# Regrouped down projections, row-based staging of the brought-in operands, a split first-layer operand build, and a reworked output tail

A Trainium2 kernel in Tile, reviewed for correctness before it was run.

## The reference

~~~python
import math
import jax, jax.numpy as jnp
from jax import lax
import numpy as np
D_MODEL = 1024
BATCH = 1
SEQ = 1024
DEPTH = 2
N_META = 16
N_MIXERS = 2
N_A_LAYERS = (DEPTH + 1) // 2
N_B_LAYERS = DEPTH // 2
SC_WIDTH = 3
D_RNN = 1280
RG_BLOCKS = 10
RG_BLOCK_DIM = D_RNN // RG_BLOCKS
RG_CONV_WIDTH = 4
RG_C = 8.0
D_FF = 2816
FFN_CONV_WIDTH = 3
RMS_EPS = 1e-6
kernel_name = "hybrid_shortconv_rglru_convffn"
def rms_norm(x, g):
    xf = x.astype(jnp.float32)
    var = jnp.mean(xf * xf, axis=-1, keepdims=True)
    return (xf * lax.rsqrt(var + RMS_EPS) * g.astype(jnp.float32)).astype(x.dtype)
def causal_dwconv(x, w):
    k_width = w.shape[0]
    t_len = x.shape[1]
    xp = jnp.pad(x, ((0, 0), (k_width - 1, 0), (0, 0)))
    y = xp[:, 0:t_len] * w[0]
    for k in range(1, k_width):
        y = y + xp[:, k:k + t_len] * w[k]
    return y
def short_conv_mixer(x, w_in, conv_w, w_out):
    h = jnp.einsum('btd,de->bte', x, w_in)
    b_gate, c_gate, v = jnp.split(h, 3, axis=-1)
    u = causal_dwconv(c_gate * v, conv_w)
    return jnp.einsum('btd,de->bte', b_gate * u, w_out)
def _lin_rec_combine(left, right):
    a_l, b_l = left
    a_r, b_r = right
    return a_l * a_r, a_r * b_l + b_r
def rglru_block(x, w_in, conv_w, conv_b, w_gate_a, b_gate_a, w_gate_x, b_gate_x, lam, w_out):
    bsz, t_len, _ = x.shape
    h = jnp.einsum('btd,de->bte', x, w_in)
    g_branch, r_branch = jnp.split(h, 2, axis=-1)
    gate = jax.nn.gelu(g_branch, approximate=True)
    u = causal_dwconv(r_branch, conv_w) + conv_b
    ub = u.reshape(bsz, t_len, RG_BLOCKS, RG_BLOCK_DIM)
    r = jax.nn.sigmoid(jnp.einsum('btki,kij->btkj', ub, w_gate_a).reshape(bsz, t_len, D_RNN) + b_gate_a)
    i = jax.nn.sigmoid(jnp.einsum('btki,kij->btkj', ub, w_gate_x).reshape(bsz, t_len, D_RNN) + b_gate_x)
    log_a = -RG_C * r.astype(jnp.float32) * jax.nn.softplus(-lam.astype(jnp.float32))
    a = jnp.exp(log_a)
    mult = jnp.sqrt(-jnp.expm1(2.0 * log_a))
    b = mult * (i * u).astype(jnp.float32)
    _, hs = lax.associative_scan(_lin_rec_combine, (a, b), axis=1)
    y = hs.astype(x.dtype) * gate
    return jnp.einsum('bte,ed->btd', y, w_out)
def conv_gated_mlp(x, w_up, conv_w, w_down):
    h = jnp.einsum('btd,df->btf', x, w_up)
    h = causal_dwconv(h, conv_w)
    g, v = jnp.split(h, 2, axis=-1)
    return jnp.einsum('btf,fd->btd', jax.nn.silu(g) * v, w_down)
def setup_inputs(seed: int = 0) -> dict:
    key = jax.random.key(seed)
    ks = jax.random.split(key, 24)
    f32 = jnp.float32
    D = D_MODEL
    def nrm(k, shape, scale):
        return jax.random.normal(k, shape, f32) * scale
    x = jax.random.normal(ks[0], (BATCH, SEQ, D), f32)
    meta_tokens = nrm(ks[1], (N_META, D), 1.0)
    norm_mix_g = 1.0 + nrm(ks[2], (DEPTH, D), 0.01)
    norm_ffn_g = 1.0 + nrm(ks[3], (DEPTH, D), 0.01)
    final_norm_g = 1.0 + nrm(ks[4], (D,), 0.01)
    sc_w_in = nrm(ks[5], (N_A_LAYERS, D, 3 * D), D ** -0.5)
    sc_conv_w = nrm(ks[6], (N_A_LAYERS, SC_WIDTH, D), SC_WIDTH ** -0.5)
    sc_w_out = nrm(ks[7], (N_A_LAYERS, D, D), D ** -0.5)
    rg_w_in = nrm(ks[8], (N_B_LAYERS, D, 2 * D_RNN), D ** -0.5)
    rg_conv_w = nrm(ks[9], (N_B_LAYERS, RG_CONV_WIDTH, D_RNN), RG_CONV_WIDTH ** -0.5)
    rg_conv_b = nrm(ks[10], (N_B_LAYERS, D_RNN), 0.01)
    rg_w_gate_a = nrm(ks[11], (N_B_LAYERS, RG_BLOCKS, RG_BLOCK_DIM, RG_BLOCK_DIM), RG_BLOCK_DIM ** -0.5)
    rg_b_gate_a = nrm(ks[12], (N_B_LAYERS, D_RNN), 0.01)
    rg_w_gate_x = nrm(ks[13], (N_B_LAYERS, RG_BLOCKS, RG_BLOCK_DIM, RG_BLOCK_DIM), RG_BLOCK_DIM ** -0.5)
    rg_b_gate_x = nrm(ks[14], (N_B_LAYERS, D_RNN), 0.01)
    a_c = jax.random.uniform(ks[15], (N_B_LAYERS, D_RNN), f32, 0.9, 0.999)
    a_base = a_c ** (1.0 / RG_C)
    rg_lambda = jnp.log(a_base) - jnp.log1p(-a_base)
    rg_w_out = nrm(ks[16], (N_B_LAYERS, D_RNN, D), D_RNN ** -0.5)
    ffn_w_up = nrm(ks[17], (DEPTH, D, 2 * D_FF), D ** -0.5)
    ffn_conv_w = nrm(ks[18], (DEPTH, FFN_CONV_WIDTH, 2 * D_FF), FFN_CONV_WIDTH ** -0.5)
    ffn_w_down = nrm(ks[19], (DEPTH, D_FF, D), D_FF ** -0.5)
    return {"x": x, "meta_tokens": meta_tokens, "norm_mix_g": norm_mix_g,
            "norm_ffn_g": norm_ffn_g, "final_norm_g": final_norm_g,
            "sc_w_in": sc_w_in, "sc_conv_w": sc_conv_w, "sc_w_out": sc_w_out,
            "rg_w_in": rg_w_in, "rg_conv_w": rg_conv_w, "rg_conv_b": rg_conv_b,
            "rg_w_gate_a": rg_w_gate_a, "rg_b_gate_a": rg_b_gate_a,
            "rg_w_gate_x": rg_w_gate_x, "rg_b_gate_x": rg_b_gate_x,
            "rg_lambda": rg_lambda, "rg_w_out": rg_w_out,
            "ffn_w_up": ffn_w_up, "ffn_conv_w": ffn_conv_w, "ffn_w_down": ffn_w_down}
def reference(x, meta_tokens, norm_mix_g, norm_ffn_g, final_norm_g,
              sc_w_in, sc_conv_w, sc_w_out,
              rg_w_in, rg_conv_w, rg_conv_b, rg_w_gate_a, rg_b_gate_a,
              rg_w_gate_x, rg_b_gate_x, rg_lambda, rg_w_out,
              ffn_w_up, ffn_conv_w, ffn_w_down):
    bsz = x.shape[0]
    meta = jnp.broadcast_to(meta_tokens.astype(x.dtype)[None], (bsz, N_META, x.shape[-1]))
    h = jnp.concatenate([meta, x], axis=1)
    for layer in range(DEPTH):
        hn = rms_norm(h, norm_mix_g[layer])
        j = layer // N_MIXERS
        if layer % N_MIXERS == 0:
            mix = short_conv_mixer(hn, sc_w_in[j], sc_conv_w[j], sc_w_out[j])
        else:
            mix = rglru_block(hn, rg_w_in[j], rg_conv_w[j], rg_conv_b[j],
                              rg_w_gate_a[j], rg_b_gate_a[j], rg_w_gate_x[j], rg_b_gate_x[j],
                              rg_lambda[j], rg_w_out[j])
        h = h + mix
        h = h + conv_gated_mlp(rms_norm(h, norm_ffn_g[layer]), ffn_w_up[layer],
                               ffn_conv_w[layer], ffn_w_down[layer])
    out = rms_norm(h, final_norm_g)
    return out[:, N_META:]
_first_inputs = setup_inputs
def setup_inputs(seed=0):
    import zlib
    import numpy as np
    out = dict(_first_inputs(seed))
    spreads = {}
    factors = {}
    for name, (base, spread) in spreads.items():
        noise = np.random.default_rng([zlib.crc32(name.encode()), seed]).standard_normal(out[name].shape)
        drawn = base * np.exp(spread * noise) if base else spread * noise
        out[name] = __import__('jax').numpy.asarray(drawn.astype(out[name].dtype))
    for name, factor in factors.items():
        out[name] = (out[name] * factor).astype(out[name].dtype)
    return out
_narrow_inputs = setup_inputs
def setup_inputs(seed=0):
    out = dict(_narrow_inputs(seed))
    wider = {'norm_mix_g': 4.14,
     'norm_ffn_g': 8.22,
     'final_norm_g': 6.48,
     'rg_b_gate_a': 12.0,
     'rg_b_gate_x': 12.0}
    for name, times in wider.items():
        mean = out[name].mean()
        out[name] = (mean + times * (out[name] - mean)).astype(out[name].dtype)
    return out
_drawn_inputs = setup_inputs
def setup_inputs(seed=0):
    import zlib
    import numpy as np
    out = dict(_drawn_inputs(seed))
    spreads = {}
    factors = {'rg_b_gate_a': 7.842, 'rg_b_gate_x': 4.965}
    for name, (base, spread) in spreads.items():
        noise = np.random.default_rng([zlib.crc32(name.encode()), seed]).standard_normal(out[name].shape)
        drawn = base * np.exp(spread * noise) if base else spread * noise
        out[name] = __import__('jax').numpy.asarray(drawn.astype(out[name].dtype))
    for name, factor in factors.items():
        out[name] = (out[name] * factor).astype(out[name].dtype)
    return out
~~~

## The kernel before

This version passed the check below.

~~~python
from contextlib import ExitStack
import concourse.bass as bass
import concourse.tile as tile
from concourse import mybir
from concourse._compat import with_exitstack
FP32 = mybir.dt.float32
F32R = mybir.dt.float32r
AF = mybir.ActivationFunctionType
ALU = mybir.AluOpType
ENG = mybir.EngineType
P = 128
D = 1024
KD = D // P
N_META = 16
SEQ = 1024
T = SEQ + N_META
D_RNN = 1280
NR = D_RNN // P
D_FF = 2816
NF = D_FF // P
EPS = 1e-6
ALL = (0, 260)
TAIL = (8, 258)
OUT = (N_META, 256)
ORDER = (1, 2, 6, 5, 7, 4, 3)
NJ = KD // 2
SC_GROUPS = (4, 4)
RG_GROUPS = (6, 4)
FF_GROUPS = ((9, 9, 4), (9, 10, 3))
PLAIN = {("sc_w_in", 0): 2, ("ffn_w_up", 0): 1, ("rg_w_in", 0): 1, ("ffn_w_up", 1): 1}
LAST = ("ffn_w_down", 1, 2)
PIECE = 4
def sc_units():
    out = []
    for i in range(0, KD, 2):
        out += [("cv", i, KD + i, 2 * KD + i), ("cv", i + 1, KD + i + 1, 2 * KD + i + 1), ("b", i, i, i + 1)]
    return out
def rg_units():
    return [("rg", i, NR + i, i) for i in range(NR)]
def ff_units():
    return [("ff", i, i, NF + i) for i in range(NF)]
def unit_block(name, layer, m0, m1, plain):
    quads = [[(2 * j + 1, m0), (2 * j + 1, m1), (2 * j, m1), (2 * j, m0)] for j in range(NJ)]
    if plain:
        return (name, layer, [t for q in quads for t in q])
    return (name, layer, [q[i] for i in range(4) for q in quads])
def unit_order(u0, n):
    out = [(u0, 1)]
    for u in range(u0, n):
        out += [(u, p) for p in (2, 6, 5, 7)]
        if u < n - 1:
            out.append((u + 1, 1))
        out += [(u, p) for p in (4, 3)]
    return out
def down_block(name, layer, groups, g):
    k0, n = sum(groups[:g]), groups[g]
    ks = range(k0, k0 + n)
    if (name, layer, g) == LAST:
        return (name, layer, [(k, m) for m in range(KD) for k in ks])
    return (name, layer, [(k, m + i) for m in range(0, KD, 2) for k in ks for i in range(2)])
def stages():
    return [
        ("sc_w_in", 0, sc_units(), PLAIN["sc_w_in", 0], "sc_w_out", SC_GROUPS),
        ("ffn_w_up", 0, ff_units(), PLAIN["ffn_w_up", 0], "ffn_w_down", FF_GROUPS[0]),
        ("rg_w_in", 0, rg_units(), PLAIN["rg_w_in", 0], "rg_w_out", RG_GROUPS),
        ("ffn_w_up", 1, ff_units(), PLAIN["ffn_w_up", 1], "ffn_w_down", FF_GROUPS[1]),
    ]
def plan():
    out = []
    for name, layer, units, n_plain, down, groups in stages():
        out += [unit_block(name, layer, m0, m1, u < n_plain) for u, (_, _, m0, m1) in enumerate(units)]
        if name == "rg_w_in":
            out += [("gates", i, [None, None]) for i in range(NR)]
        for g in range(len(groups)):
            out.append(down_block(down, layer, groups, g))
    return out
def block_cols(b):
    return len(b[2]) * P
SMALL = {}
def _lay_out_small():
    at = 0
    for name, n in (
        ("g_mix0", KD), ("g_ffn0", KD), ("g_mix1", KD), ("g_ffn1", KD), ("g_fin", KD),
        ("sc_conv", 3 * KD), ("ff_conv0", 6 * NF), ("ff_conv1", 6 * NF), ("rg_conv", 4 * NR),
        ("rg_conv_b", NR), ("b_a", NR), ("b_x", NR), ("lam", NR),
    ):
        SMALL[name] = (at, n)
        at += n
    return at
N_SMALL = _lay_out_small()
@with_exitstack
def trunk_kernel(ctx: ExitStack, tc: tile.TileContext, xt: bass.AP, small: bass.AP, ws: bass.AP, out: bass.AP):
    nc = tc.nc
    keep = ctx.enter_context(tc.tile_pool(name="keep", bufs=1))
    wpool = ctx.enter_context(tc.tile_pool(name="wpool", bufs=2))
    xpool = ctx.enter_context(tc.tile_pool(name="xpool", bufs=28))
    rpool = ctx.enter_context(tc.tile_pool(name="rpool", bufs=9))
    dram = ctx.enter_context(tc.tile_pool(name="dram", bufs=1, space=bass.MemoryType.DRAM))
    psum = ctx.enter_context(tc.tile_pool(name="psum", bufs=4, space=bass.MemoryType.PSUM))
    ctx.enter_context(tc.manual_schedule(engines={ENG.PE}))
    def banks():
        return psum.tile([P, 2, 512], FP32, tag="ps", name="ps")
    def row(name, dtype=FP32):
        return rpool.tile([P, T], dtype, tag="row", name=name, padded_shape=[P, T + 4])
    def wide_row(name):
        return rpool.tile([P, T + 4], FP32, tag="row", name=name)
    def half(t, off, tok, s):
        a, n = tok
        return t[:, off + a:off + a + 4 * n].rearrange("p (b s n) -> p b s n", b=2, s=2)[:, :, s, :]
    def flat(t, n):
        return t[:, :2 * n].rearrange("p (b n) -> p b n", b=2)
    cv = keep.tile([P, N_SMALL], FP32, name="cv")
    nc.scalar.dma_start(cv, small)
    def col(name, i):
        at, n = SMALL[name]
        return cv[:, at + i:at + i + 1]
    ones = keep.tile([P, P], F32R, name="ones")
    nc.gpsimd.memset(ones.bitcast(FP32), 1.0 / D)
    eps = keep.tile([P, 1], FP32, name="eps")
    nc.gpsimd.memset(eps, EPS)
    rn = keep.tile([P, T], FP32, name="rn")
    sp8 = keep.tile([P, NR], FP32, name="sp8")
    nsp8 = keep.tile([P, NR], FP32, name="nsp8")
    def softplus_lam():
        with tc.tile_pool(name="lamp", bufs=1) as lp:
            at, n = SMALL["lam"]
            lam = cv[:, at:at + n]
            z = lp.tile([P, NR], FP32, name="z")
            w = lp.tile([P, NR], FP32, name="w")
            w2 = lp.tile([P, NR], FP32, name="w2")
            acc = lp.tile([P, NR], FP32, name="lacc")
            nc.vector.scalar_tensor_tensor(z, lam, -1.0, lam, op0=ALU.mult, op1=ALU.max)
            nc.scalar.activation(z, z, AF.Exp, scale=-1.0)
            nc.vector.tensor_scalar_add(w, z, 2.0)
            nc.vector.reciprocal(w, w)
            nc.vector.tensor_mul(w, w, z)
            nc.vector.tensor_mul(w2, w, w)
            nc.vector.tensor_scalar(acc, w2, 2.0 / 17.0, 2.0 / 15.0, op0=ALU.mult, op1=ALU.add)
            for d in (13.0, 11.0, 9.0, 7.0, 5.0, 3.0, 1.0):
                nc.vector.tensor_mul(acc, acc, w2)
                nc.vector.tensor_scalar_add(acc, acc, 2.0 / d)
            nc.vector.tensor_mul(acc, acc, w)
            nc.vector.tensor_scalar(w2, lam, -1.0, 0.0, op0=ALU.mult, op1=ALU.max)
            nc.vector.tensor_add(acc, acc, w2)
            nc.vector.tensor_scalar_mul(sp8, acc, 8.0)
            nc.vector.tensor_scalar_mul(nsp8, acc, -8.0)
    blocks = plan()
    offsets = [0]
    for b in blocks:
        offsets.append(offsets[-1] + P * block_cols(b))
    index = {}
    for q, b in enumerate(blocks):
        index.setdefault((b[0], b[1]), []).append(q)
    def block(q):
        return ws[offsets[q]:offsets[q + 1]].rearrange("(p n) -> p n", p=P)
    C = NJ * P
    def fetch(q, at, n):
        raw = wpool.tile([P, C], FP32, tag="wraw", name="wraw", bufs=5)
        nc.sync.dma_start(raw[:, :n], block(q)[:, at:at + n])
        return raw
    def split_weights(src, n):
        hi = wpool.tile([P, C], F32R, tag="whi", name="whi", bufs=6)
        lo = wpool.tile([P, C], F32R, tag="wlo", name="wlo", bufs=6)
        nc.scalar.copy(hi[:, :n], src)
        nc.vector.tensor_sub(lo[:, :n], src, hi[:, :n].bitcast(FP32))
        return hi, lo
    def staging(tag):
        return wpool.tile([P, T], FP32, tag=tag, name=tag, bufs=1)
    def plain_piece(q, at, n):
        state = {}
        def load():
            state["raw"] = fetch(q, at, n)
        return load, lambda: split_weights(state["raw"][:, :n], n)
    def raw_piece(q, at, n):
        state = {}
        def load():
            state["raw"] = wpool.tile([P, n], FP32, tag="wgate", name="wgate", bufs=2)
            nc.sync.dma_start(state["raw"], block(q)[:, at:at + n])
        return load, lambda: state["raw"]
    def unit_pieces(q):
        st = {}
        def load(p):
            if p == 1:
                st[11] = fetch(q, 3 * C, C)
                st["s13"] = staging("s13")
                nc.sync.dma_start(st["s13"][:, :2 * C], block(q)[:, 2 * C:4 * C])
                nc.gpsimd.dma_start(st["s13"][:, :2 * C], block(q)[:, C:3 * C], accum_op=ALU.add)
            elif p == 2:
                st[12] = fetch(q, 0, C)
            elif p == 4:
                st[22] = fetch(q, C, C)
        def make(p):
            if p == 6:
                s24 = st["s24"] = staging("s24")
                nc.vector.tensor_add(s24[:, :C], st["s13"][:, :C], st[11])
                nc.vector.tensor_add(s24[:, C:2 * C], s24[:, :C], st[12])
            src = {
                1: lambda: st[11], 2: lambda: st[12], 4: lambda: st[22],
                5: lambda: st["s13"][:, :C], 7: lambda: st["s13"][:, C:2 * C],
                6: lambda: st["s24"][:, :C], 3: lambda: st["s24"][:, C:2 * C],
            }[p]()
            return split_weights(src, C)
        return {p: (lambda p=p: load(p), lambda p=p: make(p)) for p in ORDER}
    program = []
    def step(pieces, fn):
        program.append((pieces, fn))
    def hook(fn):
        program.append((None, fn))
    def run():
        pieces = []
        for ps, _ in program:
            pieces += [p for p in ps or () if p not in pieces]
        made, state = {}, {"loaded": 0, "made": 0}
        def ahead(i, last, loads=9, makes=6):
            while state["loaded"] < min(max(i + loads, last + 1), len(pieces)):
                pieces[state["loaded"]][0]()
                state["loaded"] += 1
            while state["made"] < min(max(i + makes, last + 1), len(pieces)):
                p = pieces[state["made"]]
                made[p] = p[1]()
                state["made"] += 1
        for q, (ps, fn) in enumerate(program):
            if ps is None:
                fn()
                continue
            if ps:
                at = [pieces.index(p) for p in ps]
                ahead(min(at), max(at), *((3, 2) if min(at) < NJ else ()))
            fn(*[made[p] for p in ps])
    def square(h, m, tok, engine, sq=None):
        a, e = tok[0], tok[0] + 4 * tok[1]
        if m == 0:
            nc.scalar.activation(rn[:, a:e], h[:, a:e], AF.Square)
            return
        sq = row("sq") if sq is None else sq
        nc.scalar.activation(sq[:, a:e], h[:, a:e], AF.Square)
        engine.tensor_add(rn[:, a:e], rn[:, a:e], sq[:, a:e])
    def temp(dtype=FP32):
        return wpool.tile([P, 2 * ALL[1]], dtype, tag="tt", name="tt", bufs=3)
    def add_norm(tok, after=None):
        a0, n = tok
        for b in range(2):
            parts = {}
            a = a0 + 2 * n * b
            def first(a=a, parts=parts):
                ah, al = temp(F32R), temp(F32R)
                nc.scalar.copy(ah[:, :2 * n], rn[:, a:a + 2 * n])
                nc.vector.tensor_sub(al[:, :2 * n], rn[:, a:a + 2 * n], ah[:, :2 * n].bitcast(FP32))
                parts["x"] = ah, al
            def second(a=a, parts=parts):
                ps = banks()
                for s in range(2):
                    for q, x in enumerate(parts["x"]):
                        nc.tensor.matmul(ps[:, s, :n], lhsT=ones, rhs=x[:, s * n:(s + 1) * n], start=(q == 0), stop=(q == 1))
                r = rn[:, a:a + 2 * n]
                nc.scalar.activation(r.rearrange("p (s n) -> p s n", s=2), ps[:, :, :n], AF.Sqrt, bias=eps)
                nc.vector.reciprocal(r, r)
                if after is not None:
                    after(a, a + 2 * n)
            hook(first)
            step((), second)
    X = {}
    def split_x(src, n):
        t = xpool.tile([P, 4 * ALL[1]], F32R, tag="x", name="x")
        hi, lo = t[:, :2 * n], t[:, 2 * ALL[1]:2 * ALL[1] + 2 * n]
        nc.scalar.copy(flat(hi, n), src)
        nc.vector.tensor_sub(flat(lo, n), src, flat(hi, n).bitcast(FP32))
        return hi, lo
    def quarters(h0, h1, tok):
        return [half(h, 0, tok, s) for h in (h0, h1) for s in range(2)]
    def plain_operands(j, h0, h1, tok, gain):
        n = tok[1]
        for i, (p, b) in enumerate(zip((1, "12", 2, 3), quarters(h0, h1, tok))):
            g = col(gain, 2 * j + i // 2)
            t = xpool.tile([P, 4 * ALL[1]], F32R, tag="x", name="x")
            hi, lo = X[p, j] = t[:, :2 * n], t[:, 2 * ALL[1]:2 * ALL[1] + 2 * n]
            nc.scalar.activation(flat(hi, n), b, AF.Copy, scale=g)
            nc.vector.scalar_tensor_tensor(flat(lo, n), b, g, flat(hi, n).bitcast(FP32), op0=ALU.mult, op1=ALU.subtract)
    def apply_gain(j, h0, h1, tok, gain):
        a, e = tok[0], tok[0] + 4 * tok[1]
        for m, h in ((2 * j, h0), (2 * j + 1, h1)):
            nc.scalar.activation(h[:, a:e], h[:, a:e], AF.Copy, scale=col(gain, m))
    def sum_operands(j, h0, h1, tok):
        n = tok[1]
        b11, b12, b21, b22 = quarters(h0, h1, tok)
        t1, t2 = flat(temp(), n), flat(temp(), n)
        nc.vector.tensor_sub(t1, b11, b12)
        nc.vector.scalar_tensor_tensor(t2, t1, -1.0, b22, op0=ALU.mult, op1=ALU.subtract)
        X[6, j] = split_x(t2, n)
        X[5, j] = split_x(t1, n)
        t3 = flat(temp(), n)
        nc.vector.tensor_sub(t3, b22, b12)
        X[7, j] = split_x(t3, n)
        t4 = flat(temp(), n)
        nc.vector.scalar_tensor_tensor(t4, t2, -1.0, b21, op0=ALU.mult, op1=ALU.subtract)
        X[4, j] = split_x(t4, n)
    def up(name, layer, units, tok, n_plain, new_out, finish, between=lambda u: None, in_last=(), before_pair=lambda j: None, after_plain=lambda: None):
        a, n = tok
        bank, outs = {}, {}
        qs = index[name, layer]
        def plain_unit(u, j, w):
            for m, b in ((0, 0), (0, 1), (1, 0), (1, 1)):
                if j == 0:
                    bank[u, m, b] = banks()
                ps = bank[u, m, b]
                t = slice(b * n, (b + 1) * n)
                for s in range(2):
                    k = 0
                    for odd in range(2):
                        c = ((3, 0), (2, 1))[m][odd]
                        hi, lo = (x[:, c * P:(c + 1) * P] for x in w)
                        xh, xl = X[((1, "12"), (2, 3))[odd][s], j]
                        for wt, x in ((hi, xh), (hi, xl), (lo, xh)):
                            nc.tensor.matmul(
                                ps[:, s, :n], lhsT=wt, rhs=x[:, t],
                                start=(j == 0 and k == 0), stop=(j == NJ - 1 and k == 5),
                            )
                            k += 1
                if j == NJ - 1:
                    with tc.high_priority():
                        if u not in outs:
                            outs[u] = [new_out(u, 0), new_out(u, 1)]
                        to, off = outs[u][m]
                        to = to[:, off + a + 2 * b * n:off + a + 2 * (b + 1) * n].rearrange("p (s n) -> p s n", s=2)
                        nc.scalar.activation(to, ps[:, :, :n], AF.Copy, scale=(1.0, -1.0)[m])
                        del bank[u, m, b]
        def product(u, p, w):
            which = {1: "a", 6: "a", 7: "a", 4: "a", 2: "b", 5: "c", 3: "c"}[p]
            first, last = p in (1, 2, 5), p in (4, 2, 3)
            if first:
                bank[u, which] = banks()
            ps = bank[u, which]
            hi, lo = w
            for j in range(NJ):
                c = slice(j * P, (j + 1) * P)
                xh, xl = X[p, j]
                for b in range(2):
                    t = slice(b * n, (b + 1) * n)
                    for r, (wt, x) in enumerate(((hi, xh), (hi, xl), (lo, xh))):
                        nc.tensor.matmul(
                            ps[:, b, :n], lhsT=wt[:, c], rhs=x[:, t],
                            start=(first and j == 0 and r == 0), stop=(last and j == NJ - 1 and r == 2),
                            skip_group_check=True,
                        )
            with tc.high_priority():
                take(u, p)
        def take(u, p):
            def quarter(m, s):
                t, off = outs[u][m]
                return half(t, off, tok, s)
            ga, gb, gc = (bank[u, k][:, :, :n] if (u, k) in bank else None for k in "abc")
            if p == 1:
                outs[u] = [new_out(u, 0)]
                nc.scalar.copy(quarter(0, 0), ga)
            elif p == 2:
                nc.vector.tensor_add(quarter(0, 0), gb, quarter(0, 0))
            elif p == 6:
                nc.scalar.copy(quarter(0, 1), ga)
            elif p == 7:
                outs[u].append(new_out(u, 1))
                nc.scalar.copy(quarter(1, 1), ga)
                nc.vector.tensor_add(quarter(1, 1), gc, quarter(1, 1))
            elif p == 4:
                nc.scalar.copy(quarter(1, 0), ga)
            elif p == 3:
                nc.vector.tensor_add(quarter(0, 1), gc, quarter(0, 1))
        def finish_unit(u):
            for k in "abc":
                bank.pop((u, k), None)
            finish(u, *(t for t, _ in outs.pop(u)))
        for u in range(n_plain):
            for j in range(NJ):
                if u == 0:
                    hook(lambda j=j: before_pair(j))
                step((plain_piece(qs[u], j * C, C),), lambda w, u=u, j=j: plain_unit(u, j, w))
            if u == 0:
                hook(after_plain)
        pieces = {u: unit_pieces(qs[u]) for u in range(n_plain, len(units))}
        calls = list(in_last)
        for u, p in unit_order(n_plain, len(units)):
            step((pieces[u][p],), lambda w, u=u, p=p: product(u, p, w))
            if u == len(units) - 1 and calls:
                hook(calls.pop(0))
            if (u, p) == (n_plain, 6):
                yield
                for v in range(n_plain):
                    between(v)
                    hook(lambda v=v: finish_unit(v))
            if p == 3:
                between(u)
                hook(lambda u=u: finish_unit(u))
        for c in calls:
            hook(c)
    def down(name, layer, groups, zd, tok, residual, ready, at=lambda g, m: None):
        a, n = tok
        e = a + 4 * n
        z, h = {}, {}
        starts = [sum(groups[:g]) for g in range(len(groups) + 1)]
        def bring(k):
            s = staging(("s13", "s24")[k % 2])
            nc.gpsimd.dma_start(s[:, a:e], zd[k][:, a:e])
            hi = xpool.tile([P, 4 * ALL[1]], F32R, tag="x", name="zh")
            lo = xpool.tile([P, 4 * ALL[1]], F32R, tag="x", name="zl")
            nc.scalar.copy(hi[:, a:e], s[:, a:e])
            nc.vector.tensor_sub(lo[:, a:e], s[:, a:e], hi[:, a:e].bitcast(FP32))
            z[k] = hi, lo
        def bring_some(ks):
            return lambda: [bring(k) for k in ks]
        def products(ps, w, g, c):
            t = slice(a + c * n, a + (c + 1) * n)
            for i, (hi, lo, at_) in enumerate(w):
                zh, zl = z[starts[g] + i]
                k = slice(at_ * P, (at_ + 1) * P)
                for r, (wt, x) in enumerate(((hi, zh), (hi, zl), (lo, zh))):
                    nc.tensor.matmul(ps, lhsT=wt[:, k], rhs=x[:, t], start=(i == 0 and r == 0), stop=(i == len(w) - 1 and r == 2))
        ps_of = {}
        def pair(g, m, c, w):
            k1 = groups[g]
            for i in range(c, min(c + 2, k1)):
                zh, zl = z[starts[g] + i]
                for r in range(2):
                    k = slice((2 * (i - c) + r) * P, (2 * (i - c) + r + 1) * P)
                    for b in range(2):
                        if i == 0:
                            ps_of[r, b] = banks()
                        if i == k1 - 1 and g == b == 0:
                            h[m + r] = row("h")
                        ps = ps_of[r, b]
                        for s in range(2):
                            t = slice(a + (2 * b + s) * n, a + (2 * b + s + 1) * n)
                            for q, (wt, x) in enumerate(((0, zh), (0, zl), (1, zh))):
                                nc.tensor.matmul(
                                    ps[:, s, :n], lhsT=w[wt][:, k], rhs=x[:, t],
                                    start=(i == 0 and q == 0), stop=(i == k1 - 1 and q == 2),
                                )
                        if i == k1 - 1:
                            t = h[m + r][:, a + 2 * b * n:a + 2 * (b + 1) * n].rearrange("p (s n) -> p s n", s=2)
                            with tc.high_priority():
                                if g:
                                    nc.vector.tensor_add(t, ps[:, :, :n], t)
                                else:
                                    nc.scalar.copy(t, ps[:, :, :n])
                    if i == k1 - 1 and g == 0:
                        nc.gpsimd.dma_start(h[m + r][:, a:e], residual(m + r)[:, a:e], accum_op=ALU.add)
                    if i == k1 - 1 and g == len(groups) - 1:
                        ready(m + r, h)
        def last_in_chunks(g, *parts):
            k = groups[g]
            w = [(hi, lo, c) for hi, lo in parts for c in range(PIECE)]
            end = None
            for c in range(4):
                t = slice(a + c * n, a + (c + 1) * n)
                for m in range(KD):
                    if m == 4 and c:
                        end()
                    ps = banks()
                    products(ps[:, 0, :n], w[m * k:(m + 1) * k], g, c)
                    with tc.high_priority():
                        nc.vector.tensor_add(h[m][:, t], ps[:, 0, :n], h[m][:, t])
                    end = ready(m, h, c, t) or end
            end()
        def steps():
            for g, k in enumerate(groups):
                q = index[name, layer][g]
                if (name, layer, g) == LAST:
                    step(tuple(plain_piece(q, c * C, C) for c in range(k * KD // PIECE)), lambda *w, g=g: last_in_chunks(g, *w))
                    break
                new = list(range(starts[g + 1], starts[g + 2])) if g + 1 < len(groups) else []
                for m in range(0, KD, 2):
                    if m == 2:
                        hook(bring_some(new[:14 - k]))
                        new = new[14 - k:]
                    for c in range(0, k, 2):
                        w = min(2, k - c) * 2 * P
                        step((plain_piece(q, (m * k + 2 * c) * P, w),), lambda w, g=g, m=m, c=c: pair(g, m, c, w))
                        if m == KD - 2:
                            hook(bring_some(new[:2]))
                            new = new[2:]
                    if m == KD - 2:
                        hook(bring_some(new))
                    at(g, m)
        first = list(range(groups[0]))
        return steps, [bring_some(first[i:i + 2]) for i in range(0, len(first), 2)]
    def conv(t, cin, off, wname, at, taps, a, e):
        for k in range(taps - 2, -1, -1):
            s = off - (taps - 1) + k
            nc.vector.scalar_tensor_tensor(
                t[:, a:e], cin[:, a + s:e + s], col(wname, at + k), t[:, a:e], op0=ALU.mult, op1=ALU.add
            )
    def spilled(name, n):
        return [dram.tile([P, T], FP32, name=f"{name}{i}") for i in range(n)]
    def next_operands(hd, tok, gain):
        a, e = tok[0], tok[0] + 4 * tok[1]
        def ready(m, h):
            nc.sync.dma_start(hd[m][:, a:e], h[m][:, a:e])
            j = m // 2
            pair = (j, h[m - 1], h[m], tok) if m % 2 else None
            if m == KD - 1:
                plain_operands(*pair, gain)
            square(h[m], m, tok, nc.vector if m >= KD - 2 else nc.gpsimd)
            if m % 2 and m < KD - 1:
                plain_operands(*pair, gain)
            if m in (1, 3):
                apply_gain(*pair, gain)
                sum_operands(*pair)
            if m == KD - 1:
                for j in (NJ - 2, NJ - 1):
                    pair = j, h[2 * j], h[2 * j + 1], tok
                    apply_gain(*pair, gain)
                    sum_operands(*pair)
        return ready
    rn2 = {}
    h0 = {}
    def first_operands(j):
        for m in range(2 * j, 2 * j + 2):
            h0[m] = row("h")
            nc.sync.dma_start(h0[m], xt[:, m, :])
        plain_operands(j, h0[2 * j], h0[2 * j + 1], ALL, "g_mix0")
    def first_rest():
        for j in range(NJ):
            pair = j, h0[2 * j], h0[2 * j + 1], ALL
            for m in range(2 * j, 2 * j + 2):
                square(h0[m], m, ALL, nc.vector, staging(("s13", "s24")[m % 2]))
            apply_gain(*pair, "g_mix0")
            sum_operands(*pair)
    def sc_out(u, m):
        if sc_units()[u][0] == "b" or m == 0:
            return row("c"), 0
        t = wide_row("cin")
        nc.gpsimd.memset(t[:, :2], 0.0)
        return t, 2
    zd0 = spilled("zsc", KD)
    us = {}
    def sc_finish(u, t0, t1):
        kind, i = sc_units()[u][:2]
        if kind == "cv":
            c, cin = t0, t1[:, 2:T + 2]
            nc.vector.scalar_tensor_tensor(cin, c, -1.0, cin, op0=ALU.mult, op1=ALU.mult)
            nc.vector.tensor_mul(cin, cin, rn2[0])
            nc.scalar.activation(c, cin, AF.Copy, scale=col("sc_conv", 3 * i + 2))
            conv(c, t1, 2, "sc_conv", 3 * i, 3, 0, T)
            nc.vector.tensor_mul(c, c, rn)
            us[i] = c
            return
        for k, (t, sign) in enumerate(((t0, 1.0), (t1, -1.0))):
            nc.vector.scalar_tensor_tensor(t, t, sign, us.pop(i + k), op0=ALU.mult, op1=ALU.mult)
            nc.sync.dma_start(zd0[i + k], t)
    def square_rn(a, e):
        if not rn2:
            rn2[0] = row("rn2")
        nc.vector.tensor_mul(rn2[0][:, a:e], rn[:, a:e], rn[:, a:e])
    hd = [spilled(f"h{i}_", KD) for i in range(3)]
    def mixer_then(up_args, norm, down_args, extra=None, at=None):
        steps, brings = down(*down_args, **({"at": at} if at else {}))
        gen = up(*up_args, **dict(extra or {}, in_last=brings))
        next(gen)
        add_norm(*norm)
        for _ in gen:
            pass
        steps()
    mixer_then(
        ("sc_w_in", 0, sc_units(), ALL, 2, sc_out, sc_finish), (ALL, square_rn),
        ("sc_w_out", 0, SC_GROUPS, zd0, ALL, lambda m: xt[:, m, :], next_operands(hd[0], ALL, "g_ffn0")),
        extra={"before_pair": first_operands, "after_plain": first_rest},
    )
    def ffn(layer, tok, otok, src, ready):
        zd = spilled(f"zff{layer}_", NF)
        wconv = f"ff_conv{layer}"
        a, e = tok[0], T
        oa = otok[0]
        def new_out(u, m):
            t = wide_row("cin")
            if a == 0:
                nc.gpsimd.memset(t[:, :2], 0.0)
            return t, 2
        def finish(u, g, v):
            ts = []
            for part, (cin, sign) in enumerate(((g, 1.0), (v, -1.0))):
                c = cin[:, a + 2:e + 2]
                nc.vector.scalar_tensor_tensor(c, c, sign, rn[:, a:e], op0=ALU.mult, op1=ALU.mult)
                at = 3 * (part * NF + u)
                t = row("t")
                nc.scalar.activation(t[:, oa:], cin[:, oa + 2:e + 2], AF.Copy, scale=col(wconv, at + 2))
                conv(t, cin, 2, wconv, at, 3, oa, e)
                if part == 0:
                    nc.scalar.activation(t[:, oa:], t[:, oa:], AF.Silu)
                ts.append(t)
            tg, tv = ts
            nc.vector.tensor_mul(tv[:, oa:], tv[:, oa:], tg[:, oa:])
            nc.sync.dma_start(zd[u][:, oa:], tv[:, oa:])
        mixer_then(
            ("ffn_w_up", layer, ff_units(), tok, 1, new_out, finish), (tok,),
            ("ffn_w_down", layer, FF_GROUPS[layer], zd, otok, lambda m: src[m], ready),
        )
    hook(softplus_lam)
    ffn(0, ALL, ALL, hd[0], next_operands(hd[1], ALL, "g_mix1"))
    zd1 = spilled("zrg", NR)
    rg = {}
    gate_pieces = [raw_piece(q, 0, 2 * P) for layer in range(NR) for q in index["gates", layer]]
    def rg_out(u, m):
        if m:
            return row("g"), 0
        t = wide_row("cin")
        nc.gpsimd.memset(t[:, :3], 0.0)
        return t, 3
    def rg_finish(i, cin, g):
        r = cin[:, 3:T + 3]
        nc.vector.tensor_mul(r, r, rn)
        u = row("u")
        nc.scalar.activation(u, r, AF.Identity, scale=col("rg_conv", 4 * i + 3), bias=col("rg_conv_b", i))
        conv(u, cin, 3, "rg_conv", 4 * i, 4, 0, T)
        nc.vector.scalar_tensor_tensor(g, g, -1.0, rn, op0=ALU.mult, op1=ALU.mult)
        rg[i] = u, g
    def gates(i, w):
        u, g = rg.pop(i)
        n = ALL[1]
        ra, ix, th = row("ra"), row("ix"), row("th")
        for q, (bias, got) in enumerate((("b_a", ra), ("b_x", ix))):
            c = slice(q * P, (q + 1) * P)
            for b in range(2):
                ps = banks()
                for s in range(2):
                    t = slice((2 * b + s) * n, (2 * b + s + 1) * n)
                    nc.tensor.matmul(ps[:, s, :n], lhsT=w[:, c], rhs=u[:, t], start=True, stop=True)
                t = got[:, 2 * b * n:2 * (b + 1) * n].rearrange("p (s n) -> p s n", s=2)
                with tc.high_priority():
                    nc.scalar.activation(t, ps[:, :, :n], AF.Sigmoid, bias=col(bias, i))
        nc.gpsimd.tensor_mul(ix, ix, u)
        nc.scalar.activation(th, ra, AF.Tanh, scale=sp8[:, i:i + 1])
        nc.scalar.activation(ra, ra, AF.Exp, scale=nsp8[:, i:i + 1])
        nc.scalar.activation(u, ra, AF.Square)
        nc.vector.scalar_tensor_tensor(th, u, 1.0, th, op0=ALU.add, op1=ALU.mult)
        nc.scalar.activation(th, th, AF.Sqrt)
        a = TAIL[0]
        nc.scalar.activation(g[:, a:], g[:, a:], AF.Gelu_apprx_tanh)
        nc.vector.tensor_mul(ix, ix, th)
        nc.vector.tensor_tensor_scan(th, ra, ix, 0.0, op0=ALU.mult, op1=ALU.add)
        nc.vector.tensor_mul(g[:, a:], th[:, a:], g[:, a:])
        nc.sync.dma_start(zd1[i][:, a:], g[:, a:])
    def add_gates(i):
        step((gate_pieces[i],), lambda w: gates(i, w))
    mixer_then(
        ("rg_w_in", 0, rg_units(), ALL, 1, rg_out, rg_finish), (ALL,),
        ("rg_w_out", 0, RG_GROUPS, zd1, TAIL, lambda m: hd[1][m], next_operands(hd[2], TAIL, "g_ffn1")),
        extra={"between": lambda u: add_gates(u - 1) if u else None},
        at=lambda g, m: add_gates(NR - 1) if (g, m) == (0, 0) else None,
    )
    def give_out(m, h, t):
        nc.vector.scalar_tensor_tensor(h[m][:, t], h[m][:, t], col("g_fin", m), rn[:, t], op0=ALU.mult, op1=ALU.mult)
        nc.sync.dma_start(out[:, m, t.start - N_META:t.stop - N_META], h[m][:, t])
    def last_ready(m, h, c, t):
        n = t.stop - t.start
        if m == 0:
            nc.scalar.activation(rn[:, t], h[m][:, t], AF.Square)
        else:
            sq = wpool.tile([P, 2 * ALL[1]], FP32, tag="tt", name="sq", bufs=3)
            nc.scalar.activation(sq[:, :n], h[m][:, t], AF.Square)
            (nc.vector if c == 3 else nc.gpsimd).tensor_add(rn[:, t], rn[:, t], sq[:, :n])
        if m < KD - 1:
            return None
        def end():
            ps = banks()
            nc.tensor.matmul(ps[:, 0, :n], lhsT=ones.bitcast(FP32), rhs=rn[:, t], start=True, stop=True)
            nc.scalar.activation(rn[:, t], ps[:, 0, :n], AF.Sqrt, bias=eps)
            nc.vector.reciprocal(rn[:, t], rn[:, t])
            for m in range(KD):
                give_out(m, h, t)
        return end
    ffn(1, TAIL, OUT, hd[2], last_ready)
    run()
def _by_channel(v):
    import numpy as _np
    v = _np.asarray(v)
    rows = v.reshape(-1, v.shape[-1] // P, P)
    return rows.transpose(2, 1, 0).reshape(P, -1)
def _block(inputs, b):
    import numpy as _np
    if b[0] == "gates":
        both = [inputs["rg_w_gate_a"][0, b[1]], inputs["rg_w_gate_x"][0, b[1]]]
        return _np.concatenate(both, axis=1)
    name, layer, tiles = b
    w = inputs[name][layer]
    return _np.concatenate([w[k * P:(k + 1) * P, m * P:(m + 1) * P] for k, m in tiles], axis=1)
def kernel(**inputs):
    import numpy as _np
    import concourse.bacc as _bacc
    from concourse.bass_utils import run_bass_kernel_spmd as _run
    inputs = {k: _np.asarray(v) for k, v in inputs.items()}
    tokens = _np.concatenate([inputs["meta_tokens"], inputs["x"][0]], axis=0)
    xt = _np.ascontiguousarray(tokens.T.reshape(KD, P, T).transpose(1, 0, 2))
    parts = {
        "g_mix0": inputs["norm_mix_g"][0], "g_ffn0": inputs["norm_ffn_g"][0],
        "g_mix1": inputs["norm_mix_g"][1], "g_ffn1": inputs["norm_ffn_g"][1],
        "g_fin": inputs["final_norm_g"], "sc_conv": inputs["sc_conv_w"][0],
        "ff_conv0": inputs["ffn_conv_w"][0], "ff_conv1": inputs["ffn_conv_w"][1],
        "rg_conv": inputs["rg_conv_w"][0], "rg_conv_b": inputs["rg_conv_b"][0],
        "b_a": inputs["rg_b_gate_a"][0], "b_x": inputs["rg_b_gate_x"][0], "lam": inputs["rg_lambda"][0],
    }
    small = _np.ascontiguousarray(_np.concatenate([_by_channel(parts[n]) for n in SMALL], axis=1))
    ws = _np.concatenate([_block(inputs, b).reshape(-1) for b in plan()])
    arrays = {"in_xt": xt, "in_small": small, "in_ws": ws}
    nc = _bacc.Bacc("TRN2", target_bir_lowering=False, num_devices=1)
    args = [nc.dram_tensor(n, a.shape, mybir.dt.from_np(a.dtype), kind="ExternalInput").ap() for n, a in arrays.items()]
    args.append(nc.dram_tensor("out_0", (P, KD, SEQ), FP32, kind="ExternalOutput").ap())
    with tile.TileContext(nc) as tc:
        trunk_kernel(tc, *args)
    r = _run(nc, [arrays], core_ids=[0])
    got = r.results[0]["out_0"]
    return _np.ascontiguousarray(got.transpose(2, 1, 0).reshape(1, SEQ, D))
~~~

## The change

The change rebalances the down projections: the short-conv output projection runs as a single group of eight channel tiles, and the RG-LRU and first FFN projections get more even groups. Brought-in operands are staged through row slots as well as the two staging tiles, and their low halves are computed on GpSimd to free VectorE. The first layer builds its Strassen operand sums in two parts around the second plain unit. The final norm folds the last two squares in through the ones matmul and defers output writes off the critical path.

~~~diff
--- before.py
+++ after.py
@@ -23,11 +23,11 @@
 TAIL = (8, 258)
 OUT = (N_META, 256)
 ORDER = (1, 2, 6, 5, 7, 4, 3)
 NJ = KD // 2
-SC_GROUPS = (4, 4)
-RG_GROUPS = (6, 4)
-FF_GROUPS = ((9, 9, 4), (9, 10, 3))
+SC_GROUPS = (8,)
+RG_GROUPS = (5, 5)
+FF_GROUPS = ((9, 7, 6), (9, 10, 3))
 PLAIN = {("sc_w_in", 0): 2, ("ffn_w_up", 0): 1, ("rg_w_in", 0): 1, ("ffn_w_up", 1): 1}
 LAST = ("ffn_w_down", 1, 2)
 PIECE = 4
 def sc_units():
@@ -224,18 +224,18 @@
                 fn()
                 continue
             if ps:
                 at = [pieces.index(p) for p in ps]
-                ahead(min(at), max(at), *((3, 2) if min(at) < NJ else ()))
+                ahead(min(at), max(at), *((3, 2) if min(at) < NJ - 1 else (5, 4) if min(at) < NJ else ()))
             fn(*[made[p] for p in ps])
-    def square(h, m, tok, engine, sq=None):
+    def square(h, m, tok, sq=None):
         a, e = tok[0], tok[0] + 4 * tok[1]
         if m == 0:
             nc.scalar.activation(rn[:, a:e], h[:, a:e], AF.Square)
             return
         sq = row("sq") if sq is None else sq
         nc.scalar.activation(sq[:, a:e], h[:, a:e], AF.Square)
-        engine.tensor_add(rn[:, a:e], rn[:, a:e], sq[:, a:e])
+        nc.vector.tensor_add(rn[:, a:e], rn[:, a:e], sq[:, a:e])
     def temp(dtype=FP32):
         return wpool.tile([P, 2 * ALL[1]], dtype, tag="tt", name="tt", bufs=3)
     def add_norm(tok, after=None):
         a0, n = tok
@@ -293,9 +293,9 @@
         X[7, j] = split_x(t3, n)
         t4 = flat(temp(), n)
         nc.vector.scalar_tensor_tensor(t4, t2, -1.0, b21, op0=ALU.mult, op1=ALU.subtract)
         X[4, j] = split_x(t4, n)
-    def up(name, layer, units, tok, n_plain, new_out, finish, between=lambda u: None, in_last=(), before_pair=lambda j: None, after_plain=lambda: None):
+    def up(name, layer, units, tok, n_plain, new_out, finish, between=lambda u: None, in_last=(), before_pair=lambda j: None, after_plain=lambda js: None):
         a, n = tok
         bank, outs = {}, {}
         qs = index[name, layer]
         def plain_unit(u, j, w):
@@ -372,10 +372,12 @@
             for j in range(NJ):
                 if u == 0:
                     hook(lambda j=j: before_pair(j))
                 step((plain_piece(qs[u], j * C, C),), lambda w, u=u, j=j: plain_unit(u, j, w))
-            if u == 0:
-                hook(after_plain)
+                if u == 0 and j == NJ - 1:
+                    hook(lambda: after_plain(range(2)))
+                if u == n_plain - 1 and j == NJ // 2 - 1 and u:
+                    hook(lambda: after_plain(range(2, NJ)))
         pieces = {u: unit_pieces(qs[u]) for u in range(n_plain, len(units))}
         calls = list(in_last)
         for u, p in unit_order(n_plain, len(units)):
             step((pieces[u][p],), lambda w, u=u, p=p: product(u, p, w))
@@ -396,14 +398,15 @@
         e = a + 4 * n
         z, h = {}, {}
         starts = [sum(groups[:g]) for g in range(len(groups) + 1)]
         def bring(k):
-            s = staging(("s13", "s24")[k % 2])
+            which = 2 if k < groups[0] else k % 3
+            s = row("zs") if which == 2 else staging(("s13", "s24")[which])
             nc.gpsimd.dma_start(s[:, a:e], zd[k][:, a:e])
             hi = xpool.tile([P, 4 * ALL[1]], F32R, tag="x", name="zh")
             lo = xpool.tile([P, 4 * ALL[1]], F32R, tag="x", name="zl")
             nc.scalar.copy(hi[:, a:e], s[:, a:e])
-            nc.vector.tensor_sub(lo[:, a:e], s[:, a:e], hi[:, a:e].bitcast(FP32))
+            nc.gpsimd.tensor_sub(lo[:, a:e], s[:, a:e], hi[:, a:e].bitcast(FP32))
             z[k] = hi, lo
         def bring_some(ks):
             return lambda: [bring(k) for k in ks]
         def products(ps, w, g, c):
@@ -438,42 +441,49 @@
                             with tc.high_priority():
                                 if g:
                                     nc.vector.tensor_add(t, ps[:, :, :n], t)
                                 else:
-                                    nc.scalar.copy(t, ps[:, :, :n])
+                                    nc.vector.tensor_copy(t, ps[:, :, :n])
                     if i == k1 - 1 and g == 0:
                         nc.gpsimd.dma_start(h[m + r][:, a:e], residual(m + r)[:, a:e], accum_op=ALU.add)
                     if i == k1 - 1 and g == len(groups) - 1:
                         ready(m + r, h)
         def last_in_chunks(g, *parts):
             k = groups[g]
             w = [(hi, lo, c) for hi, lo in parts for c in range(PIECE)]
-            end = None
+            root = give = None
             for c in range(4):
                 t = slice(a + c * n, a + (c + 1) * n)
                 for m in range(KD):
                     if m == 4 and c:
-                        end()
+                        root()
+                        if c < 3:
+                            give()
                     ps = banks()
                     products(ps[:, 0, :n], w[m * k:(m + 1) * k], g, c)
                     with tc.high_priority():
                         nc.vector.tensor_add(h[m][:, t], ps[:, 0, :n], h[m][:, t])
-                    end = ready(m, h, c, t) or end
-            end()
+                    if c == 3 and m == KD - 1:
+                        last_give = give
+                    root, give = ready(m, h, c, t) or (root, give)
+            root()
+            last_give()
+            give()
         def steps():
             for g, k in enumerate(groups):
                 q = index[name, layer][g]
                 if (name, layer, g) == LAST:
                     step(tuple(plain_piece(q, c * C, C) for c in range(k * KD // PIECE)), lambda *w, g=g: last_in_chunks(g, *w))
                     break
                 new = list(range(starts[g + 1], starts[g + 2])) if g + 1 < len(groups) else []
+                spare = new[:14 - k]
+                new = new[14 - k:]
                 for m in range(0, KD, 2):
-                    if m == 2:
-                        hook(bring_some(new[:14 - k]))
-                        new = new[14 - k:]
                     for c in range(0, k, 2):
                         w = min(2, k - c) * 2 * P
                         step((plain_piece(q, (m * k + 2 * c) * P, w),), lambda w, g=g, m=m, c=c: pair(g, m, c, w))
+                        if m > 0 and spare:
+                            hook(bring_some([spare.pop(0)]))
                         if m == KD - 2:
                             hook(bring_some(new[:2]))
                             new = new[2:]
                     if m == KD - 2:
@@ -496,9 +506,9 @@
             j = m // 2
             pair = (j, h[m - 1], h[m], tok) if m % 2 else None
             if m == KD - 1:
                 plain_operands(*pair, gain)
-            square(h[m], m, tok, nc.vector if m >= KD - 2 else nc.gpsimd)
+            square(h[m], m, tok)
             if m % 2 and m < KD - 1:
                 plain_operands(*pair, gain)
             if m in (1, 3):
                 apply_gain(*pair, gain)
@@ -515,13 +525,14 @@
         for m in range(2 * j, 2 * j + 2):
             h0[m] = row("h")
             nc.sync.dma_start(h0[m], xt[:, m, :])
         plain_operands(j, h0[2 * j], h0[2 * j + 1], ALL, "g_mix0")
-    def first_rest():
-        for j in range(NJ):
+    def first_rest(js):
+        if 0 in js:
+            for m in range(KD):
+                square(h0[m], m, ALL, staging(("s13", "s24")[m % 2]))
+        for j in js:
             pair = j, h0[2 * j], h0[2 * j + 1], ALL
-            for m in range(2 * j, 2 * j + 2):
-                square(h0[m], m, ALL, nc.vector, staging(("s13", "s24")[m % 2]))
             apply_gain(*pair, "g_mix0")
             sum_operands(*pair)
     def sc_out(u, m):
         if sc_units()[u][0] == "b" or m == 0:
@@ -644,29 +655,39 @@
         ("rg_w_out", 0, RG_GROUPS, zd1, TAIL, lambda m: hd[1][m], next_operands(hd[2], TAIL, "g_ffn1")),
         extra={"between": lambda u: add_gates(u - 1) if u else None},
         at=lambda g, m: add_gates(NR - 1) if (g, m) == (0, 0) else None,
     )
-    def give_out(m, h, t):
-        nc.vector.scalar_tensor_tensor(h[m][:, t], h[m][:, t], col("g_fin", m), rn[:, t], op0=ALU.mult, op1=ALU.mult)
-        nc.sync.dma_start(out[:, m, t.start - N_META:t.stop - N_META], h[m][:, t])
+    def give_out(m, h, t, c):
+        last = c == 3
+        engine = nc.vector
+        engine.scalar_tensor_tensor(h[m][:, t], h[m][:, t], col("g_fin", m), rn[:, t], op0=ALU.mult, op1=ALU.mult)
+        queue = (nc.sync, nc.scalar)[m % 2] if last else nc.sync
+        queue.dma_start(out[:, m, t.start - N_META:t.stop - N_META], h[m][:, t])
+    late = []
     def last_ready(m, h, c, t):
         n = t.stop - t.start
         if m == 0:
             nc.scalar.activation(rn[:, t], h[m][:, t], AF.Square)
         else:
             sq = wpool.tile([P, 2 * ALL[1]], FP32, tag="tt", name="sq", bufs=3)
             nc.scalar.activation(sq[:, :n], h[m][:, t], AF.Square)
-            (nc.vector if c == 3 else nc.gpsimd).tensor_add(rn[:, t], rn[:, t], sq[:, :n])
+            if c == 3 and m >= KD - 2:
+                late.append(sq)
+            else:
+                (nc.vector if c == 3 else nc.gpsimd).tensor_add(rn[:, t], rn[:, t], sq[:, :n])
         if m < KD - 1:
             return None
-        def end():
+        def root():
             ps = banks()
-            nc.tensor.matmul(ps[:, 0, :n], lhsT=ones.bitcast(FP32), rhs=rn[:, t], start=True, stop=True)
+            parts = [rn[:, t]] + [sq[:, :n] for sq in late]
+            for i, x in enumerate(parts):
+                nc.tensor.matmul(ps[:, 0, :n], lhsT=ones.bitcast(FP32), rhs=x, start=(i == 0), stop=(i == len(parts) - 1))
             nc.scalar.activation(rn[:, t], ps[:, 0, :n], AF.Sqrt, bias=eps)
             nc.vector.reciprocal(rn[:, t], rn[:, t])
+        def give():
             for m in range(KD):
-                give_out(m, h, t)
-        return end
+                give_out(m, h, t, c)
+        return root, give
     ffn(1, TAIL, OUT, hd[2], last_ready)
     run()
 def _by_channel(v):
     import numpy as _np
~~~

## The check

The check is the build for the chip, then a run in the instruction-level simulator with its race detector on. The run must end, and the outputs must be finite and agree with the reference within bounds. The ways it can end:

A. it passes
B. a data race: two accesses to the same memory (SBUF, PSUM or DRAM) that nothing orders, a PSUM bank conflict among them
C. a semaphore race: a wait that different increments can meet, or an increment or clear that is not ordered with a wait and can change what the wait sees
D. deadlock or hang: instructions wait on each other for ever, whether the build finds the cycle, the simulator stops, or the run times out
E. NaN or inf turns up in an output or on the way
F. wrong values: finite, but they differ from the reference by more than the check allows
G. a read of memory that was never written or still holds another tile's data, or an access out of bounds
H. the build refuses the kernel: no space, an operand or instruction that the hardware rules do not allow, or a check of the builder such as low-precision accumulation
I. the chip stops the program with an error

## The review, before the run

**Order of the bring calls against the spills (highest risk).** `down` returns `[bring_some(first[i:i + 2]) for i in range(0, len(first), 2)]` with `first = list(range(groups[0]))`. `up` hooks one call after each step of the last unit: `if u == len(units) - 1 and calls: hook(calls.pop(0))`.

For the short conv, `SC_GROUPS = (8,)` now gives four calls, where (4, 4) gave two. There are twelve units and the last is number 11, `("b", 6, 6, 7)`. The tail of `unit_order(2, 12)` is (11,1), (10,4), (10,3), (11,2), (11,6), (11,5), (11,7), (11,4), (11,3).

- After (11,1): bring 0, 1, written by unit 2.
- After (11,2): bring 2, 3, written by unit 5.
- After (11,6): bring 4, 5, written by unit 8.
- After (11,5): bring 6, 7.

`zd0[6]` and `zd0[7]` are written only by `nc.sync.dma_start(zd0[i + k], t)` in `sc_finish` of unit 11. That is hooked at `if p == 3`, two products after (11,7). `run()` walks `program` in order, so `nc.gpsimd.dma_start(s[:, a:e], zd[k][:, a:e])` for k = 6 and 7 is issued before any write of those DRAM tiles exists.

Tile derives dependencies from program order. It sees a read with no producer, followed by a write that must wait for that read. Nothing makes the read wait for the data. The old grouping brought 6 and 7 inside `steps()`, after `finish_unit(11)`, so it was sound.

**The same question elsewhere.**
- FFN: the first nine of 22 tiles are finished long before unit 21. Safe.
- RG: the first five need gates 0 to 4, and gates 6 is issued after unit 7. Bring 9 is hooked at m > 0, after `add_gates(NR - 1)` at (0, 0). Safe.

**`xpool`, 28 slots.**
- Short conv start: 16 plain operands plus 8 sums makes 24. The second call needs 8 more, taking 4 free slots and then the `"12"` slots released by unit 1. Safe.
- Last unit: each finished product frees four slots and each pair of brings takes four. This fits.
- Short-conv down: 16 z tiles leave 12. The sums of j = 1 wait for z releases at m = 6. PE does not depend on them there, so there is no cycle.

**`rpool`, 9 slots.**
- Squares in `first_rest` use staging tiles, and all are taken before any `apply_gain`. The first call frees four h rows for `outs[0]`.
- At RG (9,1): two rows for gate 7's inputs, two for unit 8, one for unit 9 and two `zs` make 7. Gates then need three, and the `zs` rows free without them. Safe.
- Later groups: eight h rows plus one `zs` or `sq`. Safe.

**Staging tiles, bufs=1.** At step 3 the new (5, 4) lookahead loads pieces 0 to 7. Piece 8, the first to take `s13`, is still issued after the squares.

**Tail.** `late` is filled only at c == 3, m >= 6, after chunk 2's `root()` has been issued. The two held `tt` tiles fit in three slots. `last_give` is chunk 2's `give`, and every chunk is given once. The matmul start/stop flags cover `rn` plus two parts.

**Numerics.** The squares keep the same sum. The split is unchanged; `nc.gpsimd.tensor_sub` into F32R is new but touches SBUF only.

**Least trust:** `SC_GROUPS = (8,)` against the bring hook after (11,5). The never-written read could be reported as such, surface as NaN from the fill, or jam the scheduler.

Chances: A 5%, B 3%, C 1%, D 12%, E 15%, F 4%, G 53%, H 6%, I 1%.

Forecast: G

## The result

The version produced NaN or inf.

~~~text
NonfiniteError: zsc6_89 has 133120 nan elements, 100%
~~~

## The repair

A later version passed the same check. Against the failing version:

~~~diff
--- before.py
+++ after.py
@@ -294,7 +294,7 @@
         t4 = flat(temp(), n)
         nc.vector.scalar_tensor_tensor(t4, t2, -1.0, b21, op0=ALU.mult, op1=ALU.subtract)
         X[4, j] = split_x(t4, n)
-    def up(name, layer, units, tok, n_plain, new_out, finish, between=lambda u: None, in_last=(), before_pair=lambda j: None, after_plain=lambda js: None):
+    def up(name, layer, units, tok, n_plain, new_out, finish, between=lambda u: None, in_last=(), n_late=0, before_pair=lambda j: None, after_plain=lambda js: None):
         a, n = tok
         bank, outs = {}, {}
         qs = index[name, layer]
@@ -381,7 +381,7 @@
         calls = list(in_last)
         for u, p in unit_order(n_plain, len(units)):
             step((pieces[u][p],), lambda w, u=u, p=p: product(u, p, w))
-            if u == len(units) - 1 and calls:
+            if u == len(units) - 1 and len(calls) > n_late:
                 hook(calls.pop(0))
             if (u, p) == (n_plain, 6):
                 yield
@@ -572,7 +572,7 @@
     mixer_then(
         ("sc_w_in", 0, sc_units(), ALL, 2, sc_out, sc_finish), (ALL, square_rn),
         ("sc_w_out", 0, SC_GROUPS, zd0, ALL, lambda m: xt[:, m, :], next_operands(hd[0], ALL, "g_ffn0")),
-        extra={"before_pair": first_operands, "after_plain": first_rest},
+        extra={"before_pair": first_operands, "after_plain": first_rest, "n_late": 1},
     )
     def ffn(layer, tok, otok, src, ready):
         zd = spilled(f"zff{layer}_", NF)
~~~

## Which parts matter

Each of these was run through the same check:

- only the part of the repair at lines 297 to 297 (from `def up(name, layer, units, tok, n_plain, new_out, finish, between=lamb`) of the failing version: produced NaN or inf, as before
- the repair without its part at lines 384 to 384 (from `if u == len(units) - 1 and calls:`) of the failing version: produced NaN or inf, as before
- the repair without its part at lines 575 to 575 (from `extra={"before_pair": first_operands, "after_plain": first_rest},`) of the failing version: produced NaN or inf, as before

## Why

**The fault.** The change sets `SC_GROUPS = (8,)`. In `down`, the early reads cover the whole first group: `first = list(range(groups[0]))`, returned as `[bring_some(first[i:i + 2]) for i in range(0, len(first), 2)]`. The short conv therefore now hands `up` four calls where it handed over two before.

`up` spends one call after each step of the last unit: `if u == len(units) - 1 and calls: hook(calls.pop(0))`. `sc_units()` has twelve units, so the last is unit 11, `("b", 6, 6, 7)`. `unit_order(2, 12)` ends with (11,1), (10,4), (10,3), (11,2), (11,6), (11,5), (11,7), (11,4), (11,3). The calls fall as follows:

- after (11,1): tiles 0 and 1, written when unit 2 finishes;
- after (11,2): tiles 2 and 3, written when unit 5 finishes;
- after (11,6): tiles 4 and 5, written when unit 8 finishes;
- after (11,5): tiles 6 and 7, written when unit 11 itself finishes.

That finish is hooked only at `if p == 3`, after (11,3). Its write is `nc.sync.dma_start(zd0[i + k], t)`. So `run()` issues `nc.gpsimd.dma_start(s[:, a:e], zd[k][:, a:e])` for k = 6 and 7 before any instruction has written those DRAM tiles. Tile orders accesses as the program issues them, so a later write cannot feed an earlier read.

The message fits in name and size. `zsc6` is the first of the two tiles read too early, and 133120 is 128 × 1040, that is P × T, the whole tile. This DRAM tile, never written, read as NaN in the simulator, hence "100%".

With (4, 4) only tiles 0 to 3 were read early. Tiles 4 to 7 came in through `steps()`, after unit 11 had finished.

**The repair.** `up` gains `n_late=0`. The condition becomes `len(calls) > n_late`, and the short conv passes `"n_late": 1`. Three calls are still hooked in the last unit. The fourth, for tiles 6 and 7, falls to `for c in calls: hook(c)`, which stands after the finish of unit 11. The write of each tile now precedes its read in program order, so this is a cure and does not silence a check. The other mixers keep `n_late` at 0, where the new condition equals the old.

**What the runs decide.** The signature line alone fails as before. Without the new condition, `n_late` is accepted and ignored, and the run fails as before. Without the argument, `n_late` stays 0, and the run fails as before. So the condition and the argument are both needed; the signature line carries the value between them. The repair without the signature line was not run.

The repaired version keeps the whole change: the single group of eight, the other groups, the staging by row, the GpSimd subtraction, the split operand build and the new tail. It passes, so none of these fails the check once the early read is gone. Setting `SC_GROUPS` back to (4, 4) alone should also remove the early read (not run).

**Not settled.** The outputs show no trace of which instruction the simulator stopped at, nor how far the NaN would have spread.

## On a chip

It would do harm on a chip: the code issues the read of tiles 6 and 7 before their write, so the projection would use whatever bytes the DRAM buffers held, and since these tiles are summed into all eight outputs, `h` would be wrong wherever those bytes differ from the right data, and nothing in the code would report it. This rests on the order of issue in the code; what such a buffer holds on a chip is not shown.

## The review in hindsight

The review found the cause: it counted four calls against the order of unit 11's products and saw that tiles 6 and 7 are "issued before any write of those DRAM tiles exists". It chose G at 53% and left E at 15%, so the letter was wrong.

The step that went wrong is its closing line on the outcome, "The never-written read could be reported as such, surface as NaN from the fill, or jam the scheduler". It listed three outcomes and did not argue between them. The read is in bounds: for the short conv, `a:e` is 0 to 1040, the full width of `dram.tile([P, T], FP32, name=f"{name}{i}")`. The eight tiles are separate, so nothing pointed to an earlier tile's data either. What remained was a read of memory that was never written, which the wording of G also covers; the simulator fills such memory with NaN, and here the read was reported as a nonfinite value. The worry about a jam of the scheduler, 12% under D, did not come true: the kernel built and ran as far as the NaN.

The suspicions it closed elsewhere, on the pools, the staging tiles and the tail, agree with the pass of the repaired version.

## What to carry to other kernels

When a group size or tile count also sets how many prefetches are hooked ahead, list each prefetch by its place in the program and set it beside the place where its source is written. A framework that derives order from program order cannot protect a read that is issued before its producer. Pay most attention to the data that the last unit makes, since a hook inside that unit may come before its final write. In this simulator run, a read too early of a fresh DRAM tile showed up as NaN across the whole tile; the name in the message says which tile, and the element count says that none of it had been written.
